# A change to a kernel

A Trainium2 kernel in Tile. Each change is traced through the code before it is run; then its result is given, and at the end why.

## The inputs

From the reference program:

~~~python
D_MODEL = 2048
BATCH = 1
SEQ = 256
DEPTH = 1
EPS = 1e-6
GLA_HEADS = 8
GLA_DV = D_MODEL // 2 // GLA_HEADS
GLA_DK = GLA_DV // 2
GLA_GATE_RANK = 16
GLA_GATE_NORMALIZER = 16.0
GLA_CHUNK = 64
MOBA_HEADS = 8
MOBA_HEAD_DIM = D_MODEL // 2 // MOBA_HEADS
MOBA_BLOCK = 256
MOBA_TOPK = 3
MOBA_QCHUNK = 32
ROPE_THETA = 500000.0
ROPE_DIMS = MOBA_HEAD_DIM // 4
PEER_HEADS = 8
PEER_N_KEYS = 128
PEER_N_EXPERTS = PEER_N_KEYS * PEER_N_KEYS
PEER_QUERY_DIM = 256
PEER_TOPK = 16
PEER_TOKEN_CHUNK = 128
IN_SPLITS = (GLA_HEADS * GLA_DK, GLA_HEADS * GLA_DK, GLA_HEADS * GLA_DV, GLA_HEADS * GLA_DV, GLA_GATE_RANK,
             MOBA_HEADS * MOBA_HEAD_DIM, MOBA_HEADS * MOBA_HEAD_DIM, MOBA_HEADS * MOBA_HEAD_DIM)
IN_WIDTH = sum(IN_SPLITS)
MIX_WIDTH = GLA_HEADS * GLA_DV + MOBA_HEADS * MOBA_HEAD_DIM
kernel_name = "hybrid_gla_moba_peer_adaln"
_drawn_inputs = setup_inputs
def setup_inputs(seed: int = 0) -> dict:
    key = jax.random.key(seed)
    ks = jax.random.split(key, 16)
    D = D_MODEL
    nrm = lambda k, shape, s: jax.random.normal(k, shape, jnp.float32) * s
    return {
        "x": nrm(ks[0], (BATCH, SEQ, D), 1.0),
        "c": nrm(ks[1], (BATCH, D), 1.0),
        "positions": jnp.broadcast_to(jnp.arange(SEQ, dtype=jnp.int32)[None, :], (BATCH, SEQ)),
        "w_ada": nrm(ks[2], (D, 6 * D), 0.5 * D ** -0.5),
        "b_ada": nrm(ks[3], (6 * D,), 0.01),
        "norm1_g": 1.0 + nrm(ks[4], (D,), 0.02),
        "w_in": nrm(ks[5], (D, IN_WIDTH), D ** -0.5),
        "gla_w_a2": nrm(ks[6], (GLA_GATE_RANK, GLA_HEADS * GLA_DK), GLA_GATE_RANK ** -0.5),
        "gla_b_a": nrm(ks[7], (GLA_HEADS * GLA_DK,), 0.1),
        "gla_norm_g": 1.0 + nrm(ks[8], (GLA_DV,), 0.02),
        "moba_q_norm_g": 1.0 + nrm(ks[9], (MOBA_HEAD_DIM,), 0.02),
        "moba_k_norm_g": 1.0 + nrm(ks[10], (MOBA_HEAD_DIM,), 0.02),
        "w_out": nrm(ks[11], (MIX_WIDTH, D), MIX_WIDTH ** -0.5),
        "norm2_g": 1.0 + nrm(ks[12], (D,), 0.02),
        "peer_w_q": nrm(ks[13], (D, PEER_HEADS * PEER_QUERY_DIM), D ** -0.5),
        "peer_sub_keys": nrm(ks[14], (PEER_HEADS, 2, PEER_N_KEYS, PEER_QUERY_DIM // 2), (PEER_QUERY_DIM // 2) ** -0.5),
        "peer_u": nrm(jax.random.fold_in(ks[15], 0), (PEER_N_EXPERTS, D), D ** -0.5),
        "peer_v": nrm(jax.random.fold_in(ks[15], 1), (PEER_N_EXPERTS, D), 1.0),
    }
def setup_inputs(seed=0):
    import zlib
    import numpy as np
    out = dict(_drawn_inputs(seed))
    spreads = {}
    factors = {'norm1_g': 3.979,
     'gla_b_a': 3.576,
     'gla_norm_g': 16.518,
     'moba_q_norm_g': 23.573,
     'moba_k_norm_g': 8.0,
     'norm2_g': 8.0}
    for name, (base, spread) in spreads.items():
        noise = np.random.default_rng([zlib.crc32(name.encode()), seed]).standard_normal(out[name].shape)
        drawn = base * np.exp(spread * noise) if base else spread * noise
        out[name] = __import__('jax').numpy.asarray(drawn.astype(out[name].dtype))
    for name, factor in factors.items():
        out[name] = (out[name] * factor).astype(out[name].dtype)
    return out
~~~

## The kernel

This version passes the check below. Parts that the changes do not touch are left out, as marked.

~~~python
import math
from contextlib import ExitStack
import numpy as np
import concourse.bass as bass
import concourse.tile as tile
from concourse import mybir
from concourse._compat import with_exitstack
F32 = mybir.dt.float32
F32R = mybir.dt.float32r
F16 = mybir.dt.float16
I32 = mybir.dt.int32
U32 = mybir.dt.uint32
AF = mybir.ActivationFunctionType
OP = mybir.AluOpType
AX = mybir.AxisListType
PSUM = bass.MemoryType.PSUM
D = 2048
T = 256
KB = D // 128
EPS = 1e-6
NJ = 128
GROUPS = ((0, 16), (16, 24))
DENSE = 40
HEAD = 4
AHEAD = 16
EARLY = 4
ATLAST = 1
ROOM = 8
IDLE = 1
START = 2
SPLITS = 3
LOADS = 7
EARLYX = 4
WFIRST = 5
WMORE = 2
ON_V = (121,)
ANGLES = 12
SMALL = 2
FIRST_COLS = ((0, 2), (16, 2), (2, 2), (18, 2))
FIRSTS = (7, 20, 41, 54)
ROPES = (65, 66, 69, 73)
ATTENDS = (76, 79, 79, 83, 85, 86)
GLA = 90
SILU = 98
GATE = 104
RESID = 111
LEAD = -30
SLOPE = 20
MORE = 42
GATE_SCALE = 4096.0
NEG = -3.0e38
MASKED = -1.0e30
def _pieces(value, bits, n):
    out, rest = [], value
    for _ in range(n - 1):
        e = math.floor(math.log2(abs(rest)))
        step = 2.0 ** (e - bits + 1)
        p = math.trunc(rest / step) * step
        out.append(p)
        rest -= p
    out.append(float(np.float32(rest)))
    return out
@with_exitstack
def hybrid_layer(ctx, tc, x, c, pos, w_ada0, w_ada, w_gate, b_cols, n1g, w_in, w_ga, wa2, ba, gla_g, q_g, k_g,
                 w_out, n2g, w_q, keys, u, v, out, dbg=None):
    nc = tc.nc
    V, S, G, P = nc.vector, nc.scalar, nc.gpsimd, nc.tensor
    consts = ctx.enter_context(tc.tile_pool(name="consts", bufs=1))
    hTp = ctx.enter_context(tc.tile_pool(name="hTp", bufs=4))
    dram = ctx.enter_context(tc.tile_pool(name="dram", bufs=1, space=bass.MemoryType.DRAM))
    ctx.enter_context(tc.manual_schedule(engines={mybir.EngineType.SP}))
    def dump(name, ap):
        if dbg and name in dbg:
            nc.sync.dma_start(out=dbg[name], in_=ap)
    def const(shape, dtype, name):
        return consts.tile(shape, dtype, name=name)
    ccol = const([128, KB], F32, "ccol")
    jp = const([128, 128], F32, "jp")
    G.iota(jp, pattern=[[1, 128]], base=0, channel_multiplier=-1, allow_small_or_imprecise_dtypes=True)
    ident = const([128, 128], F32, "ident")
    V.tensor_scalar(ident, jp, 0.0, None, op0=OP.is_equal)
# ... lines 82 to 84 left out
    G.iota(io128, pattern=[[1, 128]], base=0, channel_multiplier=0, allow_small_or_imprecise_dtypes=True)
    io16 = const([128, 16], F32, "io16")
    G.iota(io16, pattern=[[1, 16]], base=0, channel_multiplier=0, allow_small_or_imprecise_dtypes=True)
    nhalf = const([128, 16], F32, "nhalf")
    V.memset(nhalf, -0.5)
    bcol = const([128, 96], F32, "bcol")
    ncol = const([128, 2, KB], F32, "ncol")
    mod = const([128, 96], F32, "mod")
    acol = const([128, 2, KB], F32, "acol")
    posi = const([128, 2], I32, "posi")
    place = const([128, 2, 128], U32, "place")
    worth = const([128, 2, 128], F32, "worth")
    spread = [dram.tile([NJ - DENSE + 1, 128, 128], F32, name=f"spread{tt}") for tt in range(2)]
    def load(src, pool, width=2048):
        raw = pool.tile([128, width], F32, name="raw")
        if len(src.shape) == 3:
            nc.sync.dma_start(out=raw.rearrange("p (b n) -> p b n", b=src.shape[1]), in_=src)
        else:
            nc.sync.dma_start(out=raw, in_=src)
        return raw
    def rstd_of(pool, ss, n, width, tag):
        r = pool.tile([128, n], F32, name=tag, tag=tag)
        G.tensor_scalar(r, ss, 1.0 / width, EPS, op0=OP.mult, op1=OP.add)
        G.tensor_tensor(r, r, nhalf[:, :n], op=OP.pow)
        return r
    clock = {"PE": 0.0}
    def pe(out, lhs, rhs, **kw):
        clock["PE"] += rhs.free_size() / 1000 * (0.422 if rhs.dtype == F32R else 0.836)
        P.matmul(out, lhs, rhs, **kw)
    def mm3(ps, lh, ll, rh, rl, start, stop):
        pe(ps, lh, rh, start=start, stop=False)
        pe(ps, lh, rl, start=False, stop=False)
        pe(ps, ll, rh, start=False, stop=stop)
    sc = const([128, KB], F32, "sc")
    def ada_step(ch, b, acc, raw):
        for k in range(2):
            kb = 2 * b + k
            w = raw[:, 512 * k:512 * (k + 1)]
            if kb == 0:
                V.tensor_scalar(acc, w, sc[:, 0:1], None, op0=OP.mult)
            else:
                V.scalar_tensor_tensor(acc, w, sc[:, kb:kb + 1], acc, op0=OP.mult, op1=OP.add)
    def ada_end(ch, acc, ps):
        with tc.high_priority():
            mod_of(4 * ch, 4, acc, ps)
    def mod_of(m, n, acc, ps):
        for k in range(n):
            pe(ps[:, k:k + 1], acc[:, 128 * k:128 * (k + 1)], ones[:, 0:1], start=True, stop=True)
        V.tensor_tensor(mod[:, m:m + n], ps[:, 0:n], bcol[:, m:m + n], op=OP.add)
    def split_hi(r, pool=None, tag="hl"):
        t = (pool or hlp).tile([128, 2, 1024], F32R, name="hl", tag=tag)
        S.activation(t[:, 0], r, AF.Copy)
        return t
    def split_lo(r, t, eng):
        eng.tensor_tensor(t[:, 1], r, t[:, 0].bitcast(F32), op=OP.subtract)
        return t
    def split(r, eng):
        return split_lo(r, split_hi(r), eng)
    def shifted(k0, n, zT, which):
        full = w4([128, n, T], "full")
        for k in range(n):
            V.tensor_scalar(full[:, k], zT[:, k], acol[:, which, k0 + k:k0 + k + 1],
                            mod[:, 48 * which + k0 + k:48 * which + k0 + k + 1], op0=OP.mult, op1=OP.add)
        return full
    def hi_of(full, t=None, k0=0, n=4):
        if t is None:
            t = hTp.tile([128, 2, 4, T], F32R, name="hT")
        S.activation(t[:, 0, k0:k0 + n], full, AF.Copy)
        return t
    def lo_of(full, t, k0=0, n=4):
        V.tensor_tensor(t[:, 1, k0:k0 + n], full, t[:, 0, k0:k0 + n].bitcast(F32), op=OP.subtract)
        return t
    def a_cols(which, k0, n=4):
        V.scalar_tensor_tensor(acol[:, which, k0:k0 + n], mod[:, 48 * which + 16 + k0:48 * which + 16 + k0 + n],
                               1.0, ncol[:, which, k0:k0 + n], op0=OP.add, op1=OP.mult)
    front = ExitStack()
    pj = ctx.enter_context(tc.tile_pool(name="pj", bufs=1))
    rawp = ctx.enter_context(tc.tile_pool(name="rawp", bufs=6))
    hlp = ctx.enter_context(tc.tile_pool(name="hl1", bufs=4))
    adap = front.enter_context(tc.tile_pool(name="adap", bufs=3))
    c1 = front.enter_context(tc.tile_pool(name="c1", bufs=1))
    wk = front.enter_context(tc.tile_pool(name="wk", bufs=2))
    psA = front.enter_context(tc.tile_pool(name="psA", bufs=2, space=PSUM))
    def w4(shape, name, dtype=F32):
        return wk.tile(shape, dtype, name=name, tag="w4", bufs=3)
    def w2(shape, name, dtype=F32):
        return wk.tile(shape, dtype, name=name, tag="w2", bufs=3)
    def mm_ps(name="mm"):
        return psA.tile([128, 512], F32, name=name, tag="mm", bufs=3)
    def tp_ps(name="tp"):
        return psA.tile([128, 512], F32, name=name, tag="tp", bufs=2)
    def at_ps(name="at"):
        return psA.tile([128, 512], F32, name=name, tag="at", bufs=2)
    def big(name, slot):
        return pj.tile([128, 2048], F32, name=name, tag=f"pj{slot}")
    EN = mybir.EngineType
    ordered = ExitStack()
    ordered.enter_context(tc.manual_schedule(engines={EN.PE, EN.DVE, EN.Activation, EN.Pool}))
    def pair_of(name):
        t = hTp.tile([128, 2, 2048], F32, name=name, tag="x2", bufs=1)
        return [t[:, 0], t[:, 1]]
    nc.sync.dma_start(out=ccol, in_=c)
    chunks = [0, 4, 1, 5, 2, 6, 3, 7, 8, 9, 10, 11, 12, 16, 13, 17, 14, 18, 15, 19]
    groups = list(FIRST_COLS) + [(4 * ch, 4) for ch in chunks[2:]]
    columns = [(g, b) for g, (_, n) in enumerate(groups) for b in range(2 * n)]
    coming, due, ada = [], [], {"loaded": 0, "done": 0}
    def ada_load():
        if ada["loaded"] < len(columns):
            g, b = columns[ada["loaded"]]
            m, n = groups[g]
            coming.append((load((w_ada0[g, b] if n == 2 else w_ada[m // 4, b]), adap, 1024), m, n, b))
            ada["loaded"] += 1
    def ada_op():
        if not coming:
            return
        raw, m, n, b = coming.pop(0)
        w, nk = 128 * n, 8 // n
        if b == 0:
            ada["acc"] = psA.tile([128, 512], F32, name="acc", tag="acc", bufs=1)
        acc = ada["acc"][:, 0:w]
        for k in range(nk):
            kb = nk * b + k
            part = raw[:, w * k:w * (k + 1)]
            if kb == 0:
                V.tensor_scalar(acc, part, sc[:, 0:1], None, op0=OP.mult)
            elif kb < KB - 1:
                V.scalar_tensor_tensor(acc, part, sc[:, kb:kb + 1], acc, op0=OP.mult, op1=OP.add)
            else:
                total = adap.tile([128, 512], F32, name="total", bufs=2)
                V.scalar_tensor_tensor(total[:, 0:w], part, sc[:, kb:kb + 1], acc, op0=OP.mult, op1=OP.add)
                due.append((m, n, total))
        ada["done"] += 1
        ada_load()
    def ada_ends():
        while due:
            m, n, total = due.pop(0)
            mod_of(m, n, total, tp_ps("ada_ps"))
    def ada_until(n):
        while ada["done"] < n:
            ada_op()
            if len(due) == 2:
                ada_ends()
        ada_ends()
# ... lines 228 to 234 left out
    raws, parts = [], []
    def w_load():
        if len(raws) < len(weights_in):
            kind, q, n, i = weights_in[len(raws)][:4]
            raws.append(load(w_in[n, q, i] if kind == "in" else w_out[q, n, i // 2, i % 2], rawp, 1024))
    def w_split(eng=G):
        if len(parts) < len(weights_in):
            parts.append(split(raws[len(parts)], eng))
# ... lines 243 to 251 left out
    cmask = c1.tile([128, 128], F32, name="cmask")
    V.tensor_scalar(cmask, jp, 0.0, MASKED, op0=OP.is_gt, op1=OP.mult)
    low = c1.tile([128, 128], F32, name="low")
    V.tensor_scalar(low, jp, 0.0, 0.0625, op0=OP.is_ge, op1=OP.mult)
    V.memset(low[0:64, 64:128], 0.0)
    upp = c1.tile([128, 128], F32, name="upp")
    V.tensor_scalar(upp, jp, 0.0, 0.0625, op0=OP.is_lt, op1=OP.mult)
    V.memset(upp[64:128, 0:64], 0.0)
    allow = c1.tile([128, 128], U32, name="allow")
    V.tensor_scalar(allow, low, 0.0, None, op0=OP.is_gt)
    chunk_of = c1.tile([128, 2], F32, name="chunk_of")
# ... lines 263 to 265 left out
    ss = [wk.tile([128, 2], F32, name="ssh") for _ in range(2)]
    for i in range(START):
        ada_op()
    for tt in range(2):
# ... lines 270 to 272 left out
    for tt in range(2):
        V.tensor_tensor(ss[tt][:, 0:1], ss[tt][:, 0:1], ss[tt][:, 1:2], op=OP.add)
        for _ in range(2 - 2 * tt):
            ada_op()
        rs.append(rstd_of(wk, ss[tt][:, 0:1], 1, D, "rs"))
    for tt in range(2):
        S.activation(xs[tt], xs[tt], AF.Copy, scale=rs[tt])
    zTt = [hTp.tile([128, 2048], F32, name=name, tag="hT") for name in ("zTa", "zTb")]
    def turn_x(p2s):
        for p2 in p2s:
            ps = tp_ps()
            for k in range(2):
                for tt in range(2):
                    kb = 2 * p2 + k
                    P.transpose(ps[:, 256 * k + 128 * tt:256 * k + 128 * (tt + 1)], xs[tt][:, 128 * kb:128 * (kb + 1)], ident)
            S.activation(zTt[p2 // 4][:, 512 * (p2 % 4):512 * (p2 % 4 + 1)], ps, AF.Copy)
            yield
    for _ in turn_x(range(EARLYX)):
# ... lines 291 to 296 left out
    def first_h(q, k0=0, n=4):
        ada_until(16 * q + 4 * (k0 + n))
        yield
        a_cols(0, 4 * q + k0, n)
        zT4 = zTt[q // 2][:, 1024 * (q % 2):1024 * (q % 2 + 1)].rearrange("p (k t) -> p k t", k=4)
        full = shifted(4 * q + k0, n, zT4[:, k0:k0 + n], 0)
        yield
        h1[q] = hi_of(full, h1[q], k0, n)
        yield
        lo_of(full, h1[q], k0, n)
    def run(gen):
        for _ in gen:
            pass
    for _ in range(WMORE):
# ... lines 311 to 314 left out
    wa2t = c1.tile([32, 512], F32, name="wa2t")
    glag = c1.tile([128, 128], F32, name="glag")
    qkg = c1.tile([128, 2, 32], F32, name="qkg")
    qkcol = c1.tile([128, 2], F32, name="qkcol")
# ... lines 319 to 323 left out
    gahl = c1.tile([128, 2, KB * 16], F32R, name="gahl")
    ga = c1.tile([128, 2, 16], F32, name="ga")
    def small_loads():
        D_ = nc.sync
# ... lines 328 to 334 left out
        for tt in range(2):
# ... lines 336 to 343 left out
    cs = c1.tile([128, 2, 2, 16], F32, name="cs")
    tabs = c1.tile([128, 2, 2, 4, 16], F32, name="tabs")
    freq = c1.tile([128, 16], F32, name="freq")
# ... lines 347 to 349 left out
    posf = c1.tile([128, 2], F32, name="posf")
    ang = c1.tile([128, 2, 2, 16], F32, name="ang")
    kk = c1.tile([128, 2, 2, 16], F32, name="kk")
    magic = 1.5 * 2.0 ** 23
    def reduce_by(a, k, period, bits, n):
        V.tensor_scalar(k, a, 1.0 / period, magic, op0=OP.mult, op1=OP.add)
        V.tensor_scalar(k, k, magic, None, op0=OP.subtract)
        for p in _pieces(period, bits, n):
            V.scalar_tensor_tensor(a, k, -p, a, op0=OP.mult, op1=OP.add)
# ... lines 359 to 378 left out
    held = {}
    def project(q, n, hf, group, part):
        first, last = (q, hf) == group[0], (q, hf) == group[-1]
        if first:
# ... lines 383 to 385 left out
        for tt in range(2):
# ... lines 387 to 416 left out
    mixm = [hTp.tile([128, 2, 4, T], F32R, name="mixm", tag="hT") for _ in range(2)]
    scale = 128.0 ** -0.5
    def rope(tt, i):
# ... lines 420 to 424 left out
        ss8 = wk.tile([128, 8], F32, name="ss8")
# ... lines 426 to 448 left out
    def attend(tt, h0):
# ... lines 450 to 461 left out
        mx = wk.tile([128, nh], F32, name="mx")
        V.tensor_reduce(mx, sm, AX.X, OP.max, negate=True)
        yield
        den = wk.tile([128, nh], F32, name="den")
# ... lines 466 to 489 left out
    gaT = c1.tile([32, T], F32, name="gaT")
    V.memset(gaT, 1.0)
    mixg = []
    def gate_silu():
        for tt in range(2):
            g2 = gg[:, 1024 * tt:1024 * (tt + 1)]
            S.activation(g2, g2, AF.Silu)
        yield
        for tt in range(2):
            g3 = gg[:, 1024 * tt:1024 * (tt + 1)].rearrange("p (h d) -> p h d", h=8)
            V.tensor_tensor(g3, g3, glag[:, None, :].to_broadcast([128, 8, 128]), op=OP.mult)
            yield
    def gla():
        pgT = tp_ps("pgT")
        for tt in range(2):
# ... lines 505 to 512 left out
        for tt in range(2):
            pe(pz[tt], gaT[0:17, 128 * tt:128 * (tt + 1)], wa2t[0:17], start=True, stop=True)
        yield
        for tt in range(2):
# ... lines 517 to 519 left out
        for tt in range(2):
# ... lines 521 to 523 left out
        for tt in range(2):
# ... lines 525 to 527 left out
        for tt in range(2):
            pe(pb[tt], low, quarter(tt, 0), start=True, stop=True)
        yield
        for tt in range(2):
# ... lines 532 to 535 left out
        for tt in range(2):
# ... lines 537 to 539 left out
        for tt in range(2):
# ... lines 541 to 543 left out
        for tt in range(2):
            S.activation(quarter(tt, 3), pu[tt], AF.Exp)
        for tt in range(2):
# ... lines 547 to 558 left out
        decs = wk.tile([128, 2, 8], F32, name="dec")
        for tt in range(2):
# ... lines 561 to 566 left out
        before = [states[0][:, 0], states[0][:, 1], states[1][:, 0], states[1][:, 1]]
        V.memset(before[0], 0.0)
        pas = []
        def scores(tt, par):
            pa = at_ps("pa")
            qdT, kdT = gTT[:, 1024 * tt:1024 * tt + 512], gTT[:, 1024 * tt + 512:1024 * (tt + 1)]
            rows = slice(64 * par, 64 * par + 64)
            for h in range(4):
                cols = slice(128 * h, 128 * (h + 1))
                pe(pa[:, cols], kdT[rows, cols], qdT[rows, cols], start=True, stop=True)
            return pa
        def masked(tt, par, pa):
            am = quarter(tt, par)
            V.memset(am, 0.0)
            V.copy_predicated(am.rearrange("p (h l) -> p h l", h=4), allow[:, None, :].to_broadcast([128, 4, 128]),
                              pa.rearrange("p (h l) -> p h l", h=4))
        def update(cc):
            tt, trow = cc // 2, slice(64 * (cc % 2), 64 * (cc % 2 + 1))
            pup = tp_ps("pup")
            for hh in range(8):
                rows = slice(64 * (hh % 2), 64 * (hh % 2) + 64)
                pe(pup[rows, 128 * (hh // 2):128 * (hh // 2 + 1)], quarter(tt, 3)[trow, 64 * hh:64 * (hh + 1)],
                         gv[trow, 1024 * tt + 128 * hh:1024 * tt + 128 * (hh + 1)], start=True, stop=True)
            return pup
        def updated(cc, pup):
            for hp in range(4):
                hs, dc = slice(128 * hp, 128 * (hp + 1)), 2 * hp + cc % 2
                V.scalar_tensor_tensor(before[cc + 1][:, hs], before[cc][:, hs], decs[:, cc // 2, dc:dc + 1], pup[:, hs],
                                       op0=OP.mult, op1=OP.add)
        def read(tt):
            qdT = gTT[:, 1024 * tt:1024 * tt + 512]
            po_ = [at_ps("po0"), at_ps("po1")]
            for hh in range(8):
                par, slot = hh % 2, hh // 2
                rows, ocol = slice(64 * par, 64 * par + 64), slice(128 * slot, 128 * (slot + 1))
                for cc in range(2):
                    pe(po_[par][64 * cc:64 * (cc + 1), ocol], qdT[rows, 128 * slot + 64 * cc:128 * slot + 64 * (cc + 1)],
                             before[2 * tt + cc][rows, ocol], start=True, stop=False)
                pe(po_[par][:, ocol], quarter(tt, par)[:, 128 * slot:128 * (slot + 1)],
                         gv[:, 1024 * tt + 128 * hh:1024 * tt + 128 * (hh + 1)], start=False, stop=True)
            return po_
        def taken(tt, po_):
            oo = w4([128, 8, 128], "oo")
            sq = ges[tt][:, 0:1024].rearrange("p (h d) -> p h d", h=8)
            for par in range(2):
                o3 = po_[par].rearrange("p (h d) -> p h d", h=4)
                S.activation(oo.rearrange("p (h b) d -> p b h d", b=2)[:, par], o3, AF.Copy)
                S.activation(sq.rearrange("p (h b) d -> p b h d", b=2)[:, par], o3, AF.Square)
            return oo, sq
        def normed(tt, oo, sq):
            ss8 = wk.tile([128, 8], F32, name="ss8")
# ... lines 618 to 621 left out
            yield
            V.tensor_tensor(oo, oo, r[:, :, None].to_broadcast([128, 8, 128]), op=OP.mult)
            yield
            for h4 in range(2):
# ... lines 626 to 628 left out
                p3 = ps.rearrange("p (h t) -> p h t", h=4)
                ts = slice(128 * tt, 128 * (tt + 1))
                S.activation(mixg[h4][:, 0, :, ts], p3, AF.Copy)
                V.tensor_tensor(mixg[h4][:, 1, :, ts], p3, mixg[h4][:, 0, :, ts].bitcast(F32), op=OP.subtract)
# ... lines 633 to 647 left out
        mixg.extend(hTp.tile([128, 2, 4, T], F32R, name="mixg", tag="hT") for _ in range(2))
# ... lines 649 to 671 left out
    ssx = c1.tile([128, 2, 4], F32, name="ssx")
    x2 = pair_of("x2")
    gate1 = []
    def gate_one():
        ada_until(96)
        gate1.append(big("gate1", 3))
        for q in range(4):
            dg = w2([128, 512], "dg")
            for k in range(4):
                V.tensor_scalar(dg[:, 128 * k:128 * (k + 1)], ident, mod[:, 32 + 4 * q + k:33 + 4 * q + k], None, op0=OP.mult)
            yield
            ps = tp_ps("g1")
            pe(ps, ones, dg, start=True, stop=True)
            S.activation(gate1[0][:, 512 * q:512 * (q + 1)], ps, AF.Copy)
    def out_project(half, n, i, part):
        mix = (mixm, mixg)[half]
        ns = slice(512 * n, 512 * (n + 1))
        if i == 0:
            held["ps"] = [mm_ps(), mm_ps()]
        pss = held["ps"]
        for tt in range(2):
            for k in range(2):
                kb = 2 * i + k
                ts, cs_ = slice(128 * tt, 128 * (tt + 1)), slice(512 * k, 512 * (k + 1))
                mm3(pss[tt], mix[kb // 4][:, 0, kb % 4, ts], mix[kb // 4][:, 1, kb % 4, ts],
                    part[:, 0, cs_], part[:, 1, cs_], kb == 0, kb == 7)
        if i < 3:
            return None
        def after():
            for tt in range(2):
                t = x2[tt][:, ns]
                if half == 0:
                    S.activation(t, pss[tt], AF.Copy)
                else:
                    g = w2([128, 512], "gated")
                    V.tensor_tensor(g, pss[tt], gate1[0][:, ns], op=OP.mult)
                    V.tensor_tensor(t, t, g, op=OP.add)
                    S.activation(g, t, AF.Square, accum_out=ssx[:, tt, n:n + 1])
            if half == 1:
                active.append(turned(n))
        return after
    def residual():
        for n in range(4):
            ns = slice(512 * n, 512 * (n + 1))
            xr = [w2([128, 512], "xr") for _ in range(2)]
            for tt in range(2):
                S.dma_start(out=xr[tt], in_=x[128 * tt:128 * (tt + 1), ns])
            yield
            for tt in range(2):
                t = x2[tt][:, ns]
                V.tensor_tensor(t, t, gate1[0][:, ns], op=OP.mult)
                V.tensor_tensor(t, t, xr[tt], op=OP.add)
    z2 = []
    def turned(n):
        if n % 2 == 0:
            z2.append(big("z2", n).rearrange("p (k t) -> p k t", k=8))
        yield
        yield
        for k2 in range(2):
            ps = tp_ps()
            for k in range(2):
                for tt in range(2):
                    kb = 4 * n + 2 * k2 + k
                    P.transpose(ps[:, 256 * k + 128 * tt:256 * k + 128 * (tt + 1)], x2[tt][:, 128 * kb:128 * (kb + 1)], ident)
            k0 = 4 * (n % 2) + 2 * k2
            S.activation(z2[n // 2][:, k0:k0 + 2], ps.rearrange("p (k t) -> p k t", k=2), AF.Copy)
# ... lines 738 to 742 left out
    active, after, at = [], None, 0
    while len(parts) < SPLITS:
        w_split()
    for step, it in enumerate(items):
        ada_ends()
        if it:
            while len(raws) < min(len(weights_in), at + LOADS):
                w_load()
            w_split(V if step in ON_V else G)
            nxt = (project if it[0] == "in" else out_project)(*it[1:], parts[at])
            at += 1
        else:
            nxt = None
        while coming and 1.456 * (len(raws) + ada["loaded"]) + LEAD < clock["PE"] + (SLOPE * step + MORE * max(0, step - 58)) / 100:
            ada_op()
        if after:
            after()
        after = nxt
        active += [g for at_, g in begins if at_ == step]
        active = [g for g in active if next(g, g) is not g]
    if after:
        after()
# ... lines 765 to 770 left out
    S.dma_start(out=ktile, in_=keys)
    selt = big("sel", 5)
    rs = []
    for tt in range(2):
        ss1 = wk.tile([128, 1], F32, name="ss")
        V.tensor_reduce(ss1, ssx[:, tt], AX.X, OP.add)
        rs.append(rstd_of(wk, ss1, 1, D, "rs"))
    ada_op()
    ada_ends()
    dg = w2([128, T], "dg")
    for tt in range(2):
        V.tensor_scalar(dg[:, 128 * tt:128 * (tt + 1)], ident, rs[tt], None, op0=OP.mult)
    rows = at_ps("rows")
    pe(rows[:, 0:T], ones, dg, start=True, stop=True)
    h2 = []
    for q in range(4):
        ada_until(112 + 16 * q)
        a_cols(1, 4 * q)
        full = w4([128, 4, T], "full")
        t = hTp.tile([128, 2, 4, T], F32R, name="hT")
        for k in range(4):
            kb = 4 * q + k
            V.scalar_tensor_tensor(full[:, k], z2[kb // 8][:, kb % 8], acol[:, 1, kb:kb + 1], rows[:, 0:T],
                                   op0=OP.mult, op1=OP.mult)
            S.activation(t[:, 0, k], full[:, k], AF.Identity, bias=mod[:, 48 + kb:49 + kb])
        for k in range(4):
            kb = 4 * q + k
            V.scalar_tensor_tensor(t[:, 1, k], full[:, k], mod[:, 48 + kb:49 + kb], t[:, 0, k].bitcast(F32),
                                   op0=OP.add, op1=OP.subtract)
        h2.append(t)
    ordered.close()
    dump("mod", mod[:, 0:80])
    if dbg:
        for tt in range(2):
            dump(f"x2_{tt}", x2[tt])
        for q in range(4):
            dump(f"h2_{q}", h2[q].bitcast(F32))
    idx = const([128, 2, T], F16, "idx")
    ghl = const([128, T, 2], F16, "ghl")
    sel = selt[:, 0:768].rearrange("p (a b c) -> p a b c", a=2, b=3)
    tv = [selt[:, 1024 + 128 * tt:1152 + 128 * tt].rearrange("p (h k) -> p h k", h=8) for tt in range(2)]
    def q_head(h, mid=None):
        qt = adap.tile([128, 2, T], F32, name="qt", tag="raw")
        order = [(cc, hf) for hf in range(2) for cc in range(2)] if h == 0 else [(cc, hf) for cc in range(2) for hf in range(2)]
        parts, pq = {}, {}
        for cc, hf in order:
            if h == 0 or hf == 0:
                for f in ((hf,) if h == 0 else range(2)):
                    parts[cc, f] = split(load(w_q[2 * h + cc, f], rawp, 1024), (G, V)[cc * f])
            if hf == 0:
                pq[cc] = mm_ps("pq")
        runs = [(cc, 4 * i) for i in range(4) for cc in range(2)] if h == 0 else [(cc, 4 * i) for cc in range(2) for i in range(4)]
        for cc, k0 in runs:
            for kb in range(k0, k0 + 4):
                pt_ = parts[cc, kb // 8]
                cs_ = slice(128 * (kb % 8), 128 * (kb % 8 + 1))
                hq = h2[kb // 4]
                mm3(pq[cc][:, 0:T], pt_[:, 0, cs_], pt_[:, 1, cs_], hq[:, 0, kb % 4], hq[:, 1, kb % 4], kb == 0, kb == KB - 1)
            if mid and (cc, k0) == (0, 4):
                mid()
            if k0 == 12:
                S.activation(qt[:, cc], pq[cc][:, 0:T], AF.Copy)
        return qt
    def top_k(h, qt, pair):
        ipos, indf = pair
        for tt in range(2):
            ps = at_ps("sps")
            for cc in range(2):
                P.matmul(ps[:, 128 * cc:128 * (cc + 1)], qt[:, cc, 128 * tt:128 * (tt + 1)],
                         ktile[:, 128 * (2 * h + cc):128 * (2 * h + cc + 1)], start=True, stop=True)
            tk = w4([128, 3, 256], "tk")
            sv = tk[:, 0].rearrange("p (c k) -> p c k", c=2)
            sr = tk[:, 1].rearrange("p (c k) -> p c k", c=2)
# ... lines 844 to 847 left out
            val = wk.tile([128, 2, 16], F32, name="val")
            ind = wk.tile([128, 2, 16], U32, name="ind")
# ... lines 850 to 856 left out
            V.tensor_scalar(cf[:, 0:16], val[:, 1], val[:, 0, 0:1], None, op0=OP.add)
            V.tensor_tensor(cf[:, 16:72].rearrange("p (a b) -> p a b", a=7), val[:, 0, 1:8, None].to_broadcast([128, 7, 8]),
                            val[:, 1:2, 0:8].to_broadcast([128, 7, 8]), op=OP.add)
            V.tensor_scalar(cf[:, 72:80], val[:, 0, 8:16], val[:, 1, 0:1], None, op0=OP.add)
            tvh = tv[tt][:, h]
# ... lines 862 to 866 left out
    def pick(h, pair):
        ipos, indf = pair
        rc = selt[:, 1664:1792].bitcast(U32).rearrange("p (a k) -> p a k", a=2)
        flat = ipos.rearrange("p t h k -> p (t h k)")
        V.tensor_scalar(rc[:, 0], flat, 3, None, op0=OP.logical_shift_right)
        V.tensor_scalar(rc[:, 1], flat, 7, None, op0=OP.bitwise_and)
        ab = selt[:, 1792:2048].rearrange("p (a k) -> p a k", a=4)
        V.tensor_copy(ab[:, 0:2], rc)
        row, col, t0, t1 = (ab[:, i] for i in range(4))
        V.scalar_tensor_tensor(t0, row, 9.0, col, op0=OP.is_ge, op1=OP.mult)
        V.tensor_scalar(t1, row, 1.0, 8.0, op0=OP.is_equal, op1=OP.mult)
        V.tensor_tensor(row, row, t0, op=OP.add)
        V.tensor_tensor(col, col, t0, op=OP.subtract)
        V.tensor_scalar(row, row, 1.0, 0.0, op0=OP.subtract, op1=OP.max)
        V.tensor_tensor(col, col, t1, op=OP.add)
        eqs = []
        for tt in range(2):
            for cc in range(2):
                eq = w2([128, 2, 16, 16], "eq")
                V.tensor_tensor(eq, ab[:, cc, 32 * tt:32 * (tt + 1)].rearrange("p (h k) -> p h k", h=2)[:, :, :, None].to_broadcast([128, 2, 16, 16]),
                                io16[:, None, None, :].to_broadcast([128, 2, 16, 16]), op=OP.is_equal)
                G.tensor_tensor(eq, eq, indf[:, tt, cc, :, None, :].to_broadcast([128, 2, 16, 16]), op=OP.mult)
                eqs.append((eq, sel[:, tt, cc, 16 * h:16 * (h + 2)].rearrange("p (h k) -> p h k", h=2)))
        return eqs
    def picked(eqs):
        for eq, o in eqs:
            V.tensor_reduce(o, eq, AX.X, OP.add)
    gels = [big(f"gel{i}", i).rearrange("p (j t) -> p j t", j=8) for i in range(2)]
    def gel_of(j):
        return gels[j % AHEAD // 8][:, j % 8]
    def u_half(j, hf):
        return split(load(u[j, :, 1024 * hf:1024 * (hf + 1)], rawp, 1024), G if j < EARLY else V)
    def u_steps(j, place, parts=None):
        pa = place("pa")
        for kb in range(KB):
            if kb % 8 == 0:
                part = parts[kb // 8] if parts else u_half(j, kb // 8)
            cs_ = slice(128 * (kb % 8), 128 * (kb % 8 + 1))
            hq = h2[kb // 4]
            mm3(pa[:, 0:T], part[:, 0, cs_], part[:, 1, cs_], hq[:, 0, kb % 4], hq[:, 1, kb % 4], kb == 0, kb == KB - 1)
            if kb == KB - 1:
                S.activation(gel_of(j), pa[:, 0:T], AF.Gelu)
            if kb % 2:
                yield
    def u_block(j, place, parts=None):
        for _ in u_steps(j, place, parts):
            pass
    kept = dram.tile([2, 128, 2048], F32, name="kept")
    zeros = w4([128, 1024], "zeros")
    G.memset(zeros, 0.0)
    blank = []
    for tt in range(2):
        flat = spread[tt].rearrange("j i t -> (j i t)").rearrange("(p r n) -> p r n", p=128, n=712)
        blank += [(flat[:, 4 * r:4 * r + 4], zeros[:, None, 0:712].to_broadcast([128, 4, 712])) for r in range(4)]
    def blank_out(n):
        for _ in range(n):
            if blank:
                o, i = blank.pop(0)
                nc.sync.dma_start(out=o, in_=i)
    ctx.enter_context(tc.manual_schedule(engines={mybir.EngineType.PE}))
    qts, pair, eqs = {0: q_head(0)}, None, []
    def rank(h):
        nonlocal pair, eqs
        if h % 2 == 0:
            b0 = 1280 + 192 * (h // 2 % 2)
            pair = (selt[:, b0:b0 + 64].bitcast(U32).rearrange("p (t h k) -> p t h k", t=2, h=2),
                    selt[:, b0 + 64:b0 + 192].rearrange("p (t c h k) -> p t c h k", t=2, c=2, h=2))
        top_k(h, qts.pop(h), pair)
        picked(eqs)
        eqs = pick(h - 1, pair) if h % 2 else []
    for h in range(8):
        early = h < min(ROOM, 7)
        blank_out(2)
        if h < 7:
            qts[h + 1] = q_head(h + 1, (lambda: rank(h)) if early else None)
        else:
            for j in range(ATLAST):
                u_block(j, mm_ps)
        if h == 1:
            for tt in range(2):
                nc.sync.dma_start(out=kept[tt], in_=x2[tt])
        if not early:
            rank(h)
    picked(eqs)
    for j in range(ATLAST, EARLY):
        u_block(j, mm_ps)
    for tt in range(2):
        ex = wk.tile([128, 8, 16], F32, name="ex")
        V.tensor_tensor(ex, tv[tt], tv[tt][:, :, 0:1].to_broadcast([128, 8, 16]), op=OP.subtract)
        S.activation(ex, ex, AF.Exp)
        den = wk.tile([128, 8], F32, name="ss8")
        V.tensor_reduce(den, ex, AX.X, OP.add)
        V.reciprocal(den, den)
        V.tensor_tensor(sel[:, tt, 2].rearrange("p (h k) -> p h k", h=8), ex,
                        den[:, :, None].to_broadcast([128, 8, 16]), op=OP.mult)
        jm = wk.tile([128, 128], F32, name="jm")
        G.tensor_scalar(jm, sel[:, tt, 1], float(DENSE - 1), 0.0, op0=OP.subtract, op1=OP.max)
        ip = wk.tile([128, 128], F32, name="ip")
        G.tensor_scalar(ip, sel[:, tt, 0], 128.0, jp[:, 0:1], op0=OP.mult, op1=OP.subtract)
        V.scalar_tensor_tensor(place[:, tt], jm, 16384.0, ip, op0=OP.mult, op1=OP.add)
        G.tensor_copy(worth[:, tt], sel[:, tt, 2])
        ps = tp_ps("selT")
        for i in range(3):
            P.transpose(ps[:, 128 * i:128 * (i + 1)], sel[:, tt, i], ident)
        ts = slice(128 * tt, 128 * (tt + 1))
        V.tensor_copy(idx[:, :, ts], ps[:, 0:256].rearrange("p (c t) -> p c t", c=2))
        V.tensor_scalar(ghl[:, ts, 0], ps[:, 256:384], GATE_SCALE, None, op0=OP.mult)
# ... lines 974 to 977 left out
    gp = ctx.enter_context(tc.tile_pool(name="gp", bufs=1, reuse_waits="tile"))
    dk = ctx.enter_context(tc.tile_pool(name="dk", bufs=2, reuse_waits="tile"))
    psU = ctx.enter_context(tc.tile_pool(name="psU", bufs=1, space=PSUM, reuse_waits="tile"))
    own = [(0, 0), (1, 0), (1, 1), (2, 0), (3, 0), (3, 1)]
    banks = ["out%d%d" % o for o in own[:2]] + ["A", "rot"] + ["out%d%d" % o for o in own[2:]]
    def bank(tag, name=None, shape=(128, 512)):
        return psU.tile(list(shape), F32, name=name or tag, tag=tag)
    group_of = [n for n, (_, nj) in enumerate(GROUPS) for _ in range(nj)]
    gates = {}
    def gates_of(n):
        if n not in gates:
            if n % 2:
                gates[n] = [(0, 16, hTp.tile([128, 16, T], F32, name="G", tag="x2", bufs=1)),
                            (16, 8, pj.tile([128, 8, T], F32, name="G", tag="pj5"))]
            else:
                gates[n] = [(0, 24, gp.tile([128, 24, T], F32, name="G", tag="G"))]
        return gates[n]
    def gate_of(j):
        n = group_of[j]
        k = j - GROUPS[n][0]
        return next(t[:, k - k0] for k0, nk, t in gates_of(n) if k0 <= k < k0 + nk)
    def g_hot(n, t0, nt):
        j0, nj = GROUPS[n]
        eqj = dk.tile([128, nt, nj], F16, name="eqj")
        V.tensor_tensor(eqj, io128[:, None, j0:j0 + nj].to_broadcast([128, nt, nj]),
                        idx[:, 1, t0:t0 + nt, None].to_broadcast([128, nt, nj]), op=OP.is_equal)
        p2 = dk.tile([128, nt, 2, nj], F16, name="p2")
        V.tensor_tensor(p2, eqj[:, :, None, :].to_broadcast([128, nt, 2, nj]),
                        ghl[:, t0:t0 + nt, :, None].to_broadcast([128, nt, 2, nj]), op=OP.mult)
        p1 = []
        for t8 in range(nt // 8):
            p1.append(dk.tile([128, 8, 128], F16, name="p1"))
            V.tensor_tensor(p1[-1], io128[:, None, :].to_broadcast([128, 8, 128]),
                            idx[:, 0, t0 + 8 * t8:t0 + 8 * (t8 + 1), None].to_broadcast([128, 8, 128]), op=OP.is_equal)
        return n, t0, nt, p1, p2
    def g_mm(hot, tag):
        n, t0, nt, p1, p2 = hot
        pg = bank(tag, "pg", (128, nt, 2, GROUPS[n][1]))
        for t in range(nt):
            P.matmul(pg[:, t].rearrange("p s j -> p (s j)"), p1[t // 8][:, t % 8], p2[:, t].rearrange("p s j -> p (s j)"),
                     start=True, stop=True)
        return n, t0, nt, pg
    def g_sum(n, t0, nt, pg):
        for k0, nk, t in gates_of(n):
            nk = min(nk, GROUPS[n][1] - k0)
            if nk > 0:
                V.tensor_reduce(t[:, 0:nk, t0:t0 + nt], pg[:, :, :, k0:k0 + nk].rearrange("p t s j -> p j t s"), AX.X, OP.add)
    for h in range(8):
        for tt in range(2):
            flat = spread[tt].rearrange("j i (t o) -> (j i t) o", o=1)
            for k in range(16 * h, 16 * (h + 1)):
                G.indirect_dma_start(flat, bass.IndirectOffsetOnAxis(ap=place[:, tt, k:k + 1], axis=0), worth[:, tt, k:k + 1], None,
                                     compute_op=OP.add)
    for t in banks:
        bank(t)
    gates_of(0)
    def rest():
        for j in range(EARLY, AHEAD - 1):
            yield from u_steps(j, lambda name: bank(("A", "out30")[j % 2], name))
    steps, total, done = rest(), 8 * (AHEAD - 1 - EARLY), 0
    for ch in range(16):
        g_sum(*g_mm(g_hot(0, 16 * ch, 16), ("rot", "out31")[ch % 2]))
        while done < total * (ch + 1) // 16:
            next(steps)
            done += 1
    parts, wts, pending, dense = {}, {}, None, {}
    def gate_load(j):
        if DENSE <= j < NJ:
            dense[j] = dk.tile([128, T], F32, name="gt", bufs=4)
            for tt in range(2):
                nc.sync.dma_start(out=dense[j][:, 128 * tt:128 * (tt + 1)], in_=spread[tt][j - DENSE + 1])
    def v_hi(j, hf):
        raw = load(v[j, :, 1024 * hf:1024 * (hf + 1)], rawp, 1024)
        parts[j, hf] = split_hi(raw, *((pj, f"pj{2 + (2 * j + hf) % 3}") if j < NJ - 1 else ()))
        return raw
    def weights(j, raw):
        wf = dk.tile([128, T], F32, name="wf")
        if j < DENSE:
            V.scalar_tensor_tensor(wf, gel_of(j), 1.0 / GATE_SCALE, gate_of(j), op0=OP.mult, op1=OP.mult)
        else:
            V.tensor_tensor(wf, gel_of(j), dense.pop(j), op=OP.mult)
        wt = dk.tile([128, 2, T], F32R, name="wt")
        S.activation(wt[:, 0], wf, AF.Copy)
        split_lo(raw, parts[j, 0], V)
        V.tensor_tensor(wt[:, 1], wf, wt[:, 0].bitcast(F32), op=OP.subtract)
        wts[j] = wt
    calls = {}
    for n in range(1, len(GROUPS)):
        nt = 8 if GROUPS[n][1] > 16 else 16
        todo = [(n, t0, nt) for t0 in range(0, T, nt)]
        steps = list(range(GROUPS[n - 1][0], GROUPS[n][0] - 1))
        if n == 1:
            todo = todo[HEAD:]
        for i, step in enumerate(steps):
            calls[step] = todo[len(todo) * i // len(steps):len(todo) * (i + 1) // len(steps)]
            assert len(calls[step]) <= 2
    light = [j for j in range(14, NJ - 20) if len(calls.get(j, ())) < 2]
    ada_at = {light[i * len(light) // 32]: i for i in range(32)}
    def pieces(step):
        c = calls.get(step, [])
        return [(lambda a=a: g_hot(*a)) for a in c] + [None] * (2 - len(c))
# ... lines 1079 to 1081 left out
    for o in own:
        pout[o] = bank("out%d%d" % o)
    order = [(0, 1), (0, 0), (1, 0), (2, 1), (1, 1), (2, 0), (3, 0), (3, 1)]
    accs = dk.tile([128, 1024], F32, name="accs", bufs=1)
    for o in order:
        if o not in pout:
            acc[o] = accs[:, 512 * len(acc):512 * (len(acc) + 1)]
    first, second = pieces(0)
    pending, later = g_mm(first(), "rot"), second and second()
    ctx.enter_context(tc.manual_schedule(engines={mybir.EngineType.DVE, mybir.EngineType.Activation}))
    ups = {}
    def u_prep(j):
        if j < NJ:
            ups[j] = [u_half(j, hf) for hf in range(2)]
    u_prep(AHEAD - 1)
    weights(0, v_hi(0, 0))
    for j in range(NJ - 1):
        gate_load(j + 3)
        raws = [v_hi(j, 1)]
        u_prep(j + AHEAD)
        if j + 2 < NJ:
            raws.append(v_hi(j + 1, 0))
        if j + AHEAD - 1 < NJ:
            u_block(j + AHEAD - 1, lambda name: bank("A", name), ups.pop(j + AHEAD - 1))
        first, second = pieces(j + 1)
        if pending:
            g_sum(*pending)
            pending = None
        if j - 1 in ada_at and ada_at[j - 1] % 8 == 7:
            ada_end(20 + ada_at[j - 1] // 8, ada["acc"], bank("rot", "ada_ps"))
        q = j - (NJ - 14)
        if j == NJ - 16:
            last = gp.tile([128, 3, 2048], F32, name="back", tag="G")
            back, gate2 = [last[:, 0], last[:, 1]], last[:, 2]
            for tt in range(2):
                nc.sync.dma_start(out=back[tt], in_=kept[tt])
        if 0 <= q < 4:
            dg = dk.tile([128, 512], F32, name="ada_acc", bufs=1)
            for k in range(4):
                V.tensor_scalar(dg[:, 128 * k:128 * (k + 1)], ident, mod[:, 80 + 4 * q + k:81 + 4 * q + k], None, op0=OP.mult)
            ps = bank("A", "g2")
            P.matmul(ps, ones, dg, start=True, stop=True)
            S.activation(gate2[:, 512 * q:512 * (q + 1)], ps, AF.Copy)
        split_lo(raws[0], parts[j, 1], V)
        hot = first and first()
        wt = wts.pop(j)
        for i, (n, tt) in enumerate(order):
            js = [(j, wt)] if j < NJ - 2 else [(j, wt), (j + 1, wts[j + 1])]
            if (n, tt) in pout:
                ps, st, sp = pout[n, tt], j == 0, j == NJ - 2
            else:
                ps, st, sp = bank("rot"), True, True
            rs, ts = slice(512 * (n % 2), 512 * (n % 2 + 1)), slice(128 * tt, 128 * (tt + 1))
            for j_, w_ in js:
                pt_ = parts[j_, n // 2]
                mm3(ps, w_[:, 0, ts], w_[:, 1, ts], pt_[:, 0, rs], pt_[:, 1, rs], st and j_ == j, sp and j_ == js[-1][0])
            if (n, tt) in acc:
                if j == 0:
                    V.tensor_copy(acc[n, tt], ps)
                else:
                    V.tensor_tensor(acc[n, tt], acc[n, tt], ps, op=OP.add)
            if j == NJ - 2:
                ns = slice(512 * n, 512 * (n + 1))
                if i % 4 == 0:
                    fin = big("fin", i // 4)
                f = fin[:, 512 * (i % 4):512 * (i % 4 + 1)]
                V.tensor_tensor(f, acc[n, tt] if (n, tt) in acc else ps, gate2[:, ns], op=OP.mult)
                (G, V)[i % 2].tensor_tensor(f, f, back[tt][:, ns], op=OP.add)
                nc.sync.dma_start(out=out[128 * tt:128 * (tt + 1), ns], in_=f)
            if i == 1 and later:
                later = g_mm(later, "A")
            if i == 1 and j + 2 < NJ and not later:
                weights(j + 1, raws[1])
            if i == 3 and later:
                g_sum(*later)
                weights(j + 1, raws[1])
        later = None
        if hot:
            pending = g_mm(hot, "rot")
        later = second and second()
        if j == NJ - 3:
            raws = [v_hi(NJ - 1, hf) for hf in range(2)]
            weights(NJ - 1, raws[0])
            split_lo(raws[1], parts[NJ - 1, 1], V)
        if j in ada_at:
            n, b = divmod(ada_at[j], 8)
            if b == 0:
                ada["acc"] = dk.tile([128, 512], F32, name="ada_acc", bufs=1)
            ada_step(n, b, ada["acc"], load(w_gate[n, b], rawp, 1024))
def layout(inputs):
# ... lines 1172 to 1174 left out
    w_in = a["w_in"]
    main = np.concatenate([w_in[:, 3088:6160], w_in[:, 0:3072]], axis=1)
    return {
        "x": cc(a["x"].reshape(T, D)),
        "c": cc(a["c"].reshape(128, KB)),
        "pos": cc(a["positions"].reshape(2, 128).T),
        "w_ada0": cc(np.stack([a["w_ada"][:, 128 * m:128 * (m + n)].reshape(128, 4, 4, 256).transpose(1, 0, 2, 3)
# ... lines 1182 to 1186 left out
        "w_in": cc(main.reshape(4, 2, 2, 128, 12, 512).transpose(4, 0, 1, 3, 2, 5)).reshape(12, 4, 2, 128, 1024),
        "w_ga": cc(w_in[:, 3072:3088].reshape(KB, 128, 16).transpose(1, 0, 2)).reshape(128, KB * 16),
        "wa2": cc(a["gla_w_a2"]),
        "ba": cc(a["gla_b_a"].reshape(1, 512)),
# ... lines 1191 to 1196 left out
        "keys": cc(a["peer_sub_keys"].reshape(16, 128, 128).transpose(2, 0, 1)).reshape(128, 2048),
        "u": cc(a["peer_u"].reshape(128, 128, KB, 128).transpose(1, 3, 2, 0)).reshape(128, 128, 2048),
        "v": cc(a["peer_v"].reshape(128, 128, D).transpose(1, 0, 2)),
    }
def kernel(**inputs):
    import concourse.bacc as _bacc
    from concourse.bass_utils import run_bass_kernel_spmd as _run
    nc = _bacc.Bacc("TRN2", target_bir_lowering=False, num_devices=1)
    arrays, args = {}, []
    for name, a in layout(inputs).items():
        arrays[f"in_{name}_dram"] = a
        args.append(nc.dram_tensor(f"in_{name}_dram", a.shape, mybir.dt.from_np(a.dtype), kind="ExternalInput").ap())
    args.append(nc.dram_tensor("out_0_dram", (T, D), F32, kind="ExternalOutput").ap())
# ... lines 1210 to 1214 left out
~~~

## The check

Each version is built for the chip and then run in the instruction-level simulator with its race detector on. The run must end, and the outputs must be finite and agree with the reference within bounds. A version can fail by a data race, a semaphore race, a deadlock, NaN or inf, wrong values, a read of memory that it has not written, or a refusal by the build. The simulator fills memory that was never written with NaN and refuses most reads of bytes that still belong to an earlier tile. Tile gives a tile its slot at its first write; tiles of one tag take their slots in the order in which the code first writes them, while other ready work may be reordered; a deadlock over slots is found when the kernel is built.

## Change 1, to the kernel above

~~~diff
--- before.py
+++ after.py
@@ -1026,8 +1026,10 @@
         for tt in range(2):
             flat = spread[tt].rearrange("j i (t o) -> (j i t) o", o=1)
             for k in range(16 * h, 16 * (h + 1)):
-                G.indirect_dma_start(flat, bass.IndirectOffsetOnAxis(ap=place[:, tt, k:k + 1], axis=0), worth[:, tt, k:k + 1], None,
-                                     compute_op=OP.add)
+                nd = G.indirect_dma_start(flat, bass.IndirectOffsetOnAxis(ap=place[:, tt, k:k + 1], axis=0), worth[:, tt, k:k + 1], None,
+                                     compute_op=OP.add).ins
+                tc.add_to_no_dep_group(f"s{h}{tt}", nd)
+                tc.declare_no_dep(nd, group=f"s{h}{tt}", reason="one head's places differ")
     for t in banks:
         bank(t)
     gates_of(0)
~~~

### Trace

1. The diff has one hunk, in the `for h in range(8)` scatter loop. The instruction behind each `G.indirect_dma_start` is kept as `nd`, put in group `s{h}{tt}`, and declared free of dependencies inside that group. The buffers are `spread[tt]` (DRAM, [89, 128, 128]), `place[:, tt, k]` and `worth[:, tt, k]`. No PSUM bank, tag, shape or index changes.

2. Group membership. At h=0, tt=0, k runs 0..15 into group `s00`. At h=0, tt=1 it runs 0..15 into `s01`. At h=4, tt=0 it runs 64..79 into `s40`, and the last trip is h=7, tt=1, k=112..127, into `s71`. That makes 16 groups of 16 DMAs. Each group targets one tensor, and names such as `s40` do not coincide.

3. Does column block 16h..16h+15 hold one head? `pick` hands `picked` the target `sel[:, tt, cc, 16 * h:16 * (h + 2)]`, viewed as two heads of 16, and `worth` copies `sel[:, tt, 2]` in the same layout. So yes: the block holds head h's 16 experts.

4. Addresses inside one DMA. `ip` is `sel[:, tt, 0] * 128 - jp[:, 0:1]`. `jp` comes from an iota with `channel_multiplier=-1`, so column 0 holds -p and ip = 128*i + p. The place is 16384*jm + 128*i + p. The partition p differs across the 128 elements, so no index repeats within one DMA. The largest place is 88*16384 + 127*128 + 127 = 1458175, the last element of 89*16384 = 1458176 and below 2^24. In bounds and exact.

5. Are the places of two DMAs in one group different for the same token? A head's 16 experts are distinct pairs (i, j). The place, however, uses `jm = max(j - 39, 0)` from `float(DENSE - 1), 0.0, op0=OP.subtract, op1=OP.max`. For j >= 40, jm is 1..88 and the map is one to one. For j = 0..39, jm is always 0. Example: pairs (5, 3) and (5, 27) for token p both give 0*16384 + 640 + p. The stated reason "one head's places differ" holds for experts and for planes 1..88, but not for plane 0.

6. Does such a pair occur with these inputs? `top_k` forms candidates from the sums of two sorted lists: `val[:, 1]` all 16 with `val[:, 0, 0:1]`, then 7 by 8, then 8. The best first key i therefore normally appears with several second keys j. About 40/128 of the second keys lie below 40. With some five columns chosen on the best row, two or more fall below 40 in roughly half the cases. There are 256 tokens times 8 heads = 2048 cases, so such pairs are practically certain. The omitted lines of `top_k` do not alter the sixteen distinct pairs or the clamp.

7. What orders two such DMAs now? Before the change, both write the same `flat`, so the tracker put the later one behind the earlier one's completion. With the declaration that edge goes within a group. They read different columns of `place` and `worth`, so no other operand links them. Issue on the gpsimd queue remains, but the Trainium skill's DMA page says two DMAs through the same engine and queue are not ordered and that only the completion semaphore orders them. It also says an accumulating DMA reads its destination and writes later, with another write in between lost. So the plane 0 elements have two unordered read-modify-writes.

8. Does this spoil the values? `gate_load` reads `spread[tt][j - DENSE + 1]` for j = 40..127, hence planes 1..88. Plane 0 is never read, and the j < 40 gates come from `gate_of`. A lost addition in plane 0 cannot reach `out`. The numeric comparison would hold, but the race remains a conflict on DRAM bytes.

9. Other edges. Groups `s00` and `s10` differ, so two heads sharing an expert keep their order. The zero fills from `blank_out` are outside all groups: 4 pieces of 4*712 floats over 128 partitions cover all 1458176 elements, and those edges stay. `gate_load` is also outside the groups, so its wait stays, provided all 16 members are remembered as writers, which the printed text does not settle.

10. Weighing. Nothing here creates NaN, a wait cycle, extra space or an illegal operand. The fault found is step 5 with step 7: clamped places coincide in plane 0 while nothing orders the accumulates. A detector using real addresses meets it, and one using the whole tensor as extent meets it at once. Only one that leaves out indirect accumulates or trusts queue order would let it by. The forecast is a data race on `spread`.

Verdict before the run: it fails with a data race (chance of passing: 24 in 100).

### Result

The version failed with a data race.

~~~text
RaceCondition: Single-core race (core 0)
READ(spread0_85) without proper synchronization with prior op WRITE(spread0_85) that updates DMASW0_49 to 16, but this READ only waited on DMASW0_49 >= 0. Both are SDMA packets (numbered per (queue, engine) ring, over the whole run, in the order their producers registered them): prior is packet #0 on SWDGE queue 0 (qPoolDynamic) engine 6; current is packet #1 on SWDGE queue 0 (qPoolDynamic) engine 6: same ring (engine 6), but no packet from #0 up to (not including) #1 carries DMB, and a bit on the later packet itself orders nothing before it. Remedy: DMB on the earlier packet (or one between t [cut]
Prior Instruction I-6273 :  PL DMACopy wait:S[DVE_49]>=1111 out=[dt.float32@spread0_85_set:[[1, 1458176], [1, 1]]] in=[dt.float32@worth_84_set:[[256, 128], [1, 1]], dt.uint32@place_83_set:[[256, 128], [1, 1]], R[Pool_last_index_6271]] queue=qPoolDynamic mode=Copy oob_is_err=True cce_op=AluOpType.add single_packet=False ant_dge_precooked=False  update:S[DMASW0_49]+=16
Current Instruction I-6276 :  PL DMACopy out=[dt.float32@spread0_85_set:[[1, 1458176], [1, 1]]] in=[dt.float32@worth_84_set+1:[[256, 128], [1, 1]], dt.uint32@place_83_set+1:[[256, 128], [1, 1]], R[Pool_last_index_6274]] queue=qPoolDynamic mode=Copy oob_is_err=True cce_op=AluOpType.add single_packet=False ant_dge_precooked=False  update:S[DMASW1_49]+=16
~~~

## Trying a fix

Steps 5 to 7 found it: I-6273 and I-6276 are columns 0 and 1 of `worth`, group `s00`. Packet #1's READ meets packet #0's WRITE on engine 6's ring, ordered by nothing. Planes for every j, without the clamp, make one head's places differ. The message is cut within its remedy.

~~~diff
--- before.py
+++ after.py
@@ -95,5 +95,5 @@
     place = const([128, 2, 128], U32, "place")
     worth = const([128, 2, 128], F32, "worth")
-    spread = [dram.tile([NJ - DENSE + 1, 128, 128], F32, name=f"spread{tt}") for tt in range(2)]
+    spread = [dram.tile([NJ, 128, 128], F32, name=f"spread{tt}") for tt in range(2)]
     def load(src, pool, width=2048):
         raw = pool.tile([128, width], F32, name="raw")
@@ -917,6 +917,6 @@
     blank = []
     for tt in range(2):
-        flat = spread[tt].rearrange("j i t -> (j i t)").rearrange("(p r n) -> p r n", p=128, n=712)
-        blank += [(flat[:, 4 * r:4 * r + 4], zeros[:, None, 0:712].to_broadcast([128, 4, 712])) for r in range(4)]
+        flat = spread[tt].rearrange("j i t -> (j i t)").rearrange("(p r n) -> p r n", p=128, n=1024)
+        blank += [(flat[:, 4 * r:4 * r + 4], zeros[:, None, 0:1024].to_broadcast([128, 4, 1024])) for r in range(4)]
     def blank_out(n):
         for _ in range(n):
@@ -960,9 +960,7 @@
         V.tensor_tensor(sel[:, tt, 2].rearrange("p (h k) -> p h k", h=8), ex,
                         den[:, :, None].to_broadcast([128, 8, 16]), op=OP.mult)
-        jm = wk.tile([128, 128], F32, name="jm")
-        G.tensor_scalar(jm, sel[:, tt, 1], float(DENSE - 1), 0.0, op0=OP.subtract, op1=OP.max)
         ip = wk.tile([128, 128], F32, name="ip")
         G.tensor_scalar(ip, sel[:, tt, 0], 128.0, jp[:, 0:1], op0=OP.mult, op1=OP.subtract)
-        V.scalar_tensor_tensor(place[:, tt], jm, 16384.0, ip, op0=OP.mult, op1=OP.add)
+        V.scalar_tensor_tensor(place[:, tt], sel[:, tt, 1], 16384.0, ip, op0=OP.mult, op1=OP.add)
         G.tensor_copy(worth[:, tt], sel[:, tt, 2])
         ps = tp_ps("selT")
@@ -1048,5 +1046,5 @@
             dense[j] = dk.tile([128, T], F32, name="gt", bufs=4)
             for tt in range(2):
-                nc.sync.dma_start(out=dense[j][:, 128 * tt:128 * (tt + 1)], in_=spread[tt][j - DENSE + 1])
+                nc.sync.dma_start(out=dense[j][:, 128 * tt:128 * (tt + 1)], in_=spread[tt][j])
     def v_hi(j, hf):
         raw = load(v[j, :, 1024 * hf:1024 * (hf + 1)], rawp, 1024)
~~~

Distinct pairs (i, j) now give distinct places up to 2097151, below 2^24, and the fills cover 128 * 16 * 1024 elements. The reported ring pairs one token's partition with itself, which suits real addresses. Should the detector take the whole tensor as extent, the race stays. A second fault may show between groups, or at `gate_load`, if Tile forgets group members as writers. The first reading seems likelier. Chance of passing: 76 in 100.

The patched version passed the check.

The run confirms that with distinct places the group declarations can stay; the patched version was not run on a chip. The patch cures the fault and keeps all of the change, but enlarges `spread` from 89 to 128 planes and the fills with it. Sixteen spare planes chosen by slot could serve too, untested. The forecast's "pairs one token's partition with itself" goes beyond the message, which names engine 6 and no partition; that two equal places belong to one token follows from step 4, where each place carries p. That one head's sixteen pairs are distinct rests partly on left-out lines of `top_k`; the passing run agrees with it for these inputs.

## Why change 1 failed

The Trainium skill's DMA page gives the rule: an accumulate reads its destination and writes it later, and a read that must follow an earlier DMA's write needs that DMA's completion semaphore. Within one ring a later write does come after an earlier read, but a later read is not ordered after an earlier write. Before the change, the tracked edge on `spread[tt]` supplied that wait. Without it, the places must differ. On a chip an addition could be lost in plane 0, but `gate_load` read only planes 1 to 88, so by the code the output would likely survive that.

The trace in hindsight. Steps 5 and 7 decided it together: the clamp makes places coincide, and the declaration removes the only edge. Recounted for the failing version: 16 groups of 16 DMAs; largest place 88*16384 + 16256 + 127 = 1458175; zero fill 4*4*712*128 = 1458176; about 0.50 for two or more of five columns below 40. Step 6 assumed the five columns and leaned on the partly omitted `top_k`, so its rate is an estimate; its last sentence, that the omitted lines keep the sixteen pairs distinct, was likewise not shown by the printed code. Step 10's doubts are settled: the detector does not trust queue order to put a later read after an earlier write, and the pass with the declarations kept bears out that it goes by real addresses. On step 9, the passing run showed no race between groups, against the zero fills or at `gate_load`; how Tile remembers the 16 writers is still not printed. In the patched version the largest place is 127*16384 + 16383 = 2097151 and the fill 4*4*1024*128 = 2097152.

To carry over. When a change declares accumulating indirect DMAs independent, compute the final scatter index after every clamp; where two can coincide, look for a completion wait between them, because a shared queue or ring does not put the later one's read after the earlier one's write.
